# A change to a kernel

A Trainium2 kernel in Tile. Each change is traced through the code before it is run; then its result is given, and at the end why.

## The inputs

From the reference program:

~~~python
D_MODEL = 1024
BATCH = 1
SEQ = 256
DEPTH = 2
D_FF = 2816
CHUNK = 128
A_GROUPS = 4
A_GROUP_CH = 128
A_HALF = A_GROUPS * A_GROUP_CH
N_HEADS = 8
HEAD_DIM = 64
ATT_W = N_HEADS * HEAD_DIM
IDX_HEADS = 8
IDX_DIM = 64
TOPK_MAX = 256
Q_BLOCK = 128
ROPE_THETA = 10000.0
EPS = 1e-6
SPLIT_SIZES = (A_HALF, A_HALF, ATT_W, ATT_W, ATT_W, IDX_HEADS * IDX_DIM, IDX_DIM, IDX_HEADS, D_MODEL, D_MODEL)
SPLIT_POINTS = tuple(int(v) for v in np.cumsum(SPLIT_SIZES)[:-1])
N_IN = int(sum(SPLIT_SIZES))
kernel_name = "hybrid_gmlp_dsa_macaron"
_drawn_inputs = setup_inputs
def setup_inputs(seed: int = 0) -> dict:
    key = jax.random.key(seed)
    ks = jax.random.split(key, 20)
    f32 = jnp.float32
    def nrm(k, shape, scale):
        return jax.random.normal(k, shape, f32) * scale
    def gain(k, shape):
        return 1.0 + 0.05 * jax.random.normal(k, shape, f32)
    return {
        "x": jax.random.normal(ks[0], (BATCH, SEQ, D_MODEL), f32),
        "ffn1_norm": gain(ks[1], (DEPTH, D_MODEL)),
        "ffn1_w_gu": nrm(ks[2], (DEPTH, D_MODEL, 2 * D_FF), D_MODEL ** -0.5),
        "ffn1_w_down": nrm(ks[3], (DEPTH, D_FF, D_MODEL), D_FF ** -0.5),
        "mix_norm": gain(ks[4], (DEPTH, D_MODEL)),
        "w_in": nrm(ks[5], (DEPTH, D_MODEL, N_IN), D_MODEL ** -0.5),
        "b_gate": nrm(ks[6], (DEPTH, 2 * D_MODEL), 0.02),
        "gmlp_ln_g": gain(ks[7], (DEPTH, A_HALF)),
        "gmlp_ln_b": nrm(ks[8], (DEPTH, A_HALF), 0.02),
        "gmlp_w_s": nrm(ks[9], (DEPTH, A_GROUPS, CHUNK, CHUNK), 0.5 * CHUNK ** -0.5),
        "gmlp_b_s": 1.0 + 0.1 * jax.random.normal(ks[10], (DEPTH, A_GROUPS, CHUNK), f32),
        "w_pa": nrm(ks[11], (DEPTH, A_HALF, D_MODEL), A_HALF ** -0.5),
        "w_pb": nrm(ks[12], (DEPTH, ATT_W, D_MODEL), ATT_W ** -0.5),
        "w_out": nrm(ks[13], (DEPTH, D_MODEL, D_MODEL), D_MODEL ** -0.5),
        "ffn2_norm": gain(ks[14], (DEPTH, D_MODEL)),
        "ffn2_w_gu": nrm(ks[15], (DEPTH, D_MODEL, 2 * D_FF), D_MODEL ** -0.5),
        "ffn2_w_down": nrm(ks[16], (DEPTH, D_FF, D_MODEL), D_FF ** -0.5),
        "final_norm": gain(ks[17], (D_MODEL,)),
    }
def setup_inputs(seed=0):
    import zlib
    import numpy as np
    out = dict(_drawn_inputs(seed))
    spreads = {}
    factors = {'b_gate': 8.0, 'gmlp_ln_g': 5.261, 'gmlp_ln_b': 8.0}
    for name, (base, spread) in spreads.items():
        noise = np.random.default_rng([zlib.crc32(name.encode()), seed]).standard_normal(out[name].shape)
        drawn = base * np.exp(spread * noise) if base else spread * noise
        out[name] = __import__('jax').numpy.asarray(drawn.astype(out[name].dtype))
    for name, factor in factors.items():
        out[name] = (out[name] * factor).astype(out[name].dtype)
    return out
~~~

## The kernel

This version passes the check below.

~~~python
from contextlib import ExitStack
import numpy as np
import concourse.bass as bass
import concourse.tile as tile
from concourse import mybir
from concourse.masks import make_identity
from concourse._compat import with_exitstack
F32 = mybir.dt.float32
F32R = mybir.dt.float32r
I32 = mybir.dt.int32
AF = mybir.ActivationFunctionType
OP = mybir.AluOpType
AX = mybir.AxisListType
PSUM = bass.MemoryType.PSUM
P = 128
T = 256
D = 1024
DEPTH = 2
DFF = 2816
FC = DFF // 256
NH = 8
HD = 64
TOPK = 64
GW = 424
EPS = 1e-6
SC_FILL = -3.0e38
SC_TAKEN = -3.4e38
NEG = -1.0e30
IDX_SCALE = float(np.float32(64 ** -0.5) * np.float32(8 ** -0.5))
RAW_BUFS = 4
SPL_BUFS = 6
@with_exitstack
def hybrid_kernel(ctx: ExitStack, tc: tile.TileContext, a: dict, out: bass.AP):
    nc = tc.nc
    V, S, G, PE = nc.vector, nc.scalar, nc.gpsimd, nc.tensor
    const = ctx.enter_context(tc.tile_pool(name="const", bufs=1))
    wraw = ctx.enter_context(tc.tile_pool(name="wraw", bufs=RAW_BUFS))
    wspl = ctx.enter_context(tc.tile_pool(name="wspl", bufs=SPL_BUFS))
    keep = ctx.enter_context(tc.tile_pool(name="keep", bufs=1))
    work = ctx.enter_context(tc.tile_pool(name="work", bufs=2))
    psum = ctx.enter_context(tc.tile_pool(name="psum", bufs=2, space=PSUM))
    def bank(tag, bufs):
        return psum.tile([P, 512], F32, name=tag, tag=tag, bufs=bufs)
    X = [keep.tile([P, D], F32, name=f"x{t}") for t in range(2)]
    specs = []
    for l in range(DEPTH):
        def ffn(f):
            def gu(j):
                for q in range(4):
                    specs.append((a[f"gu{f}"][l, j, q], 2, 512))
            def dn(j):
                for kk in range(2):
                    specs.append((a[f"dn{f}"][l, 2 * j + kk], 1, 1024))
            for j in range(FC):
                gu(j)
                if j:
                    dn(j - 1)
            dn(FC - 1)
        ffn(1)
        for kind, c in PROJ:
            for q in range(4):
                if kind == "w":
                    specs.append((a["win"][l, c, q], 2, 512))
                else:
                    specs.append((a["wg"][l, c, q], 2, GW))
        for k in range(4):
            specs.append((a["pa"][l, k], 1, 1024))
        for k in range(4):
            specs.append((a["pb"][l, k], 1, 1024))
        for k in range(8):
            specs.append((a["wo"][l, k], 1, 1024))
        ffn(2)
    raws, wts = {}, {}
    state = {"dma": 0, "split": 0, "use": 0}
    def issue_dma():
        n = state["dma"]
        if n >= len(specs):
            return
        src, k, w = specs[n]
        r = wraw.tile([P, 1024], F32, name="raw", tag="raw")
        nc.sync.dma_start(r[:, :k * w], src)
        raws[n] = r
        state["dma"] = n + 1
    def issue_split():
        n = state["split"]
        if n >= len(specs):
            return
        while state["dma"] <= n:
            issue_dma()
        _, k, w = specs[n]
        r = raws.pop(n)
        hi = wspl.tile([P, 1024], F32R, name="hi", tag="hi")
        lo = wspl.tile([P, 1024], F32R, name="lo", tag="lo")
        m = k * w
        S.copy(hi[:, :m], r[:, :m])
        V.tensor_tensor(lo[:, :m], r[:, :m], hi[:, :m].bitcast(F32), OP.subtract)
        wts[n] = (hi[:, :m].rearrange("p (k w) -> p k w", k=k),
                  lo[:, :m].rearrange("p (k w) -> p k w", k=k))
        state["split"] = n + 1
        issue_dma()
    def take(count):
        n = state["use"]
        state["use"] = n + count
        while state["split"] < n + count:
            issue_split()
        return list(range(n, n + count))
    def done(n):
        wts.pop(n)
        issue_split()
    for t in range(2):
        for h in range(2):
            nc.sync.dma_start(X[t][:, h * 512:(h + 1) * 512], a["x"][t, :, h * 512:(h + 1) * 512])
    gains = const.tile([P, 3 * DEPTH, 8], F32, name="gains")
    nc.sync.dma_start(gains, a["gains"])
    for _ in range(RAW_BUFS):
        issue_dma()
    ident = const.tile([P, P], F32, name="ident")
    make_identity(nc, ident)
    cs = const.tile([P, 2, 2, HD], F32, name="cs")
    nc.scalar.dma_start(cs, a["rope"])
    def bcast(dst, src):
        nc.scalar.dma_start(dst, bass.AP(tensor=src.tensor, offset=src.offset, ap=[[0, P]] + [list(x) for x in src.ap]))
    def rsqrt(dst, v, scale, tag):
        m = work.tile([P, 1], F32, name="rs_m", tag="rs_m")
        V.tensor_scalar(m, v, scale, EPS, op0=OP.mult, op1=OP.add)
        sh = work.tile([P, 1], I32, name="rs_s", tag="rs_s")
        V.tensor_scalar(sh, m.bitcast(I32), 1, None, op0=OP.logical_shift_right)
        y = work.tile([P, 1], F32, name="rs_y", tag="rs_y")
        V.tensor_scalar(y.bitcast(I32), sh, -1.0, 1597463007.0, op0=OP.mult, op1=OP.add)
        for i in range(3):
            u = work.tile([P, 1], F32, name="rs_u", tag="rs_u")
            V.scalar_tensor_tensor(u, y, m, y, op0=OP.mult, op1=OP.mult)
            V.tensor_scalar(u, u, -0.5, 1.5, op0=OP.mult, op1=OP.add)
            V.tensor_tensor(dst if i == 2 else y, y, u, OP.mult)
    rstd = [None, None]
    xhi, xlo = [None, None], [None, None]
    def stats(t):
        junk = work.tile([P, D], mybir.dt.bfloat16, name="junk", tag="junk", bufs=1)
        ss = work.tile([P, 1], F32, name="ss", tag="ss")
        S.activation(junk, X[t], AF.Square, accum_out=ss)
        rstd[t] = work.tile([P, 1], F32, name="rstd", tag="rstd", bufs=4)
        rsqrt(rstd[t], ss, 1.0 / D, "x")
    def new_xT(t):
        xhi[t] = keep.tile([P, 8, P], F32R, name=f"xhi{t}", tag=f"xhi{t}")
        xlo[t] = keep.tile([P, 8, P], F32R, name=f"xlo{t}", tag=f"xlo{t}")
    def xT_half(t, h, src, gain):
        tr = bank("tr", 2)
        for i in range(4):
            PE.transpose(tr[:, i * P:(i + 1) * P], src[:, h * 512 + i * P:h * 512 + (i + 1) * P], ident)
        if gain is None:
            v = tr.rearrange("p (k q) -> p k q", k=4)
            S.copy(xhi[t][:, 4 * h:4 * h + 4, :], v)
            V.tensor_tensor(xlo[t][:, 4 * h:4 * h + 4, :], v,
                            xhi[t][:, 4 * h:4 * h + 4, :].bitcast(F32), OP.subtract)
            return
        for i in range(4):
            k = 4 * h + i
            g = gains[:, gain, k:k + 1]
            S.activation(xhi[t][:, k, :], tr[:, i * P:(i + 1) * P], AF.Copy, scale=g)
            V.scalar_tensor_tensor(xlo[t][:, k, :], tr[:, i * P:(i + 1) * P], g,
                                   xhi[t][:, k, :].bitcast(F32), op0=OP.mult, op1=OP.subtract)
    def mm3(dst, shi, slo, whi, wlo, start, stop):
        PE.matmul(dst, shi, whi, start=start, stop=False)
        PE.matmul(dst, shi, wlo, start=False, stop=False)
        PE.matmul(dst, slo, whi, start=False, stop=stop)
    hooks = []
    def run_hooks():
        todo = hooks[:]
        hooks.clear()
        for f in todo:
            f()
    def proj(tiles, t, w, last, mid=True):
        ps = bank("acc", 2)
        for q, n in enumerate(tiles):
            whi, wlo = wts[n]
            for kk in range(2):
                k = 2 * q + kk
                mm3(ps[:, :w], xhi[t][:, k, :], xlo[t][:, k, :], whi[:, kk, :], wlo[:, kk, :],
                    k == 0, k == 7)
            if last:
                done(n)
            if q == 1 and mid:
                run_hooks()
        return ps
    def ffn_sub(l, f, gain_next):
        acc = [[None, None], [None, None]]
        hT = {}
        def h_evac(j, t, ps):
            sg = work.tile([P, 256], F32, name="sg", tag="sg")
            S.activation(sg, ps[:, :256], AF.Silu, scale=rstd[t])
            h = work.tile([P, 256], F32, name="h", tag="h", bufs=3)
            V.scalar_tensor_tensor(h, ps[:, 256:], rstd[t], sg, op0=OP.mult, op1=OP.mult)
            return h
        def h_trans(j, t, h):
            tr = bank("tr", 2)
            for i in range(2):
                PE.transpose(tr[:, i * P:(i + 1) * P], h[:, i * P:(i + 1) * P], ident)
            hh = work.tile([P, 2, P], F32R, name="hh", tag="hh", bufs=4)
            hl = work.tile([P, 2, P], F32R, name="hl", tag="hl", bufs=4)
            v = tr[:, :256].rearrange("p (k q) -> p k q", k=2)
            S.copy(hh, v)
            V.tensor_tensor(hl, v, hh.bitcast(F32), OP.subtract)
            hT[j, t] = (hh, hl)
        def down(j, t, tiles, last):
            hh, hl = hT[j, t]
            for n2 in range(2):
                if j == 0:
                    acc[t][n2] = bank("dn", 4)
                for kk in range(2):
                    whi, wlo = wts[tiles[kk]]
                    c = slice(n2 * 512, (n2 + 1) * 512)
                    mm3(acc[t][n2], hh[:, kk, :], hl[:, kk, :], whi[:, 0, c], wlo[:, 0, c],
                        j == 0 and kk == 0, False)
            if last:
                for kk in range(2):
                    done(tiles[kk])
        for j in range(FC):
            tiles = take(4)
            h0 = h_evac(j, 0, proj(tiles, 0, 512, False))
            h1 = h_evac(j, 1, proj(tiles, 1, 512, True))
            h_trans(j, 0, h0)
            if j == 0:
                hooks.append(lambda h1=h1: h_trans(0, 1, h1))
                continue
            if j < FC - 1:
                dt = take(2)
                down(j - 1, 0, dt, False)
                h_trans(j, 1, h1)
                down(j - 1, 1, dt, True)
        dt = take(4)
        js = (FC - 2, FC - 1)
        def tail(t, n2, pre=None):
            for idx, j in enumerate(js):
                hh, hl = hT[j, t]
                for kk in range(2):
                    n = dt[2 * idx + kk]
                    whi, wlo = wts[n]
                    c = slice(n2 * 512, (n2 + 1) * 512)
                    mm3(acc[t][n2], hh[:, kk, :], hl[:, kk, :], whi[:, 0, c], wlo[:, 0, c],
                        False, idx == 1 and kk == 1)
                    if t == 1 and n2 == 1:
                        done(n)
                if pre is not None and idx == 0:
                    pre()
        tail(0, 0, pre=lambda: h_trans(FC - 1, 1, h1))
        residual(0, 0, acc[0][0], 0.5)
        tail(0, 1)
        residual(0, 1, acc[0][1], 0.5)
        if gain_next is not None:
            new_xT(0)
        tail(1, 0, pre=None if gain_next is None else lambda: xT_half(0, 0, X[0], gain_next))
        residual(1, 0, acc[1][0], 0.5)
        if gain_next is not None:
            xT_half(0, 1, X[0], gain_next)
        stats(0)
        tail(1, 1)
        residual(1, 1, acc[1][1], 0.5)
        stats(1)
        if gain_next is not None:
            hooks.append(lambda: next_t1(gain_next))
    def next_t1(gain):
        new_xT(1)
        xT_half(1, 0, X[1], gain)
        xT_half(1, 1, X[1], gain)
    def residual(t, n2, ps, scale):
        c = slice(n2 * 512, (n2 + 1) * 512)
        V.scalar_tensor_tensor(X[t][:, c], ps, scale, X[t][:, c], op0=OP.mult, op1=OP.add)
    def mixer(l):
        bs = work.tile([P, 4], F32, name="bs", tag="bs", bufs=1)
        nc.scalar.dma_start(bs, a["bs"][l])
        ws = work.tile([P, 4, P], F32, name="ws", tag="ws", bufs=1)
        nc.scalar.dma_start(ws, a["ws"][l])
        G.affine_select(ws, ws, pattern=[[0, 4], [1, P]], compare_op=OP.is_ge, fill=0.0, base=0,
                        channel_multiplier=-1)
        lng = work.tile([P, 512], F32, name="lng", tag="lng", bufs=1)
        bcast(lng, a["lng"][l])
        lnb = work.tile([P, 512], F32, name="lnb", tag="lnb", bufs=1)
        bcast(lnb, a["lnb"][l])
        qT = keep.tile([P, 4, T], F32, name="qT", tag="qT")
        kT = keep.tile([P, 4, T], F32, name="kT", tag="kT")
        qiT = keep.tile([P, 4, T], F32, name="qiT", tag="qiT")
        kiT = keep.tile([P, T], F32, name="kiT")
        vv = keep.tile([P, 2, 512], F32, name="vv")
        uu = keep.tile([P, 2, 512], F32, name="uu")
        gg = keep.tile([P, 2, 2048], F32, name="gg", tag="gg")
        wi = keep.tile([P, 2, 8], F32, name="wi")
        vn = [None, None]
        def rope(dst, src, t, heads, copies=1):
            w = heads * HD
            C = cs[:, t, 0, :]
            Sn = cs[:, t, 1, :]
            v = src.rearrange("p (h d) -> p h d", d=HD)
            t1 = work.tile([P, 512], F32, name="rp1", tag="rp1", bufs=1)
            t2 = work.tile([P, 512], F32, name="rp2", tag="rp2", bufs=2)
            a1 = t1[:, :w].rearrange("p (h d) -> p h d", d=HD)
            a2 = t2[:, :w].rearrange("p (h d) -> p h d", d=HD)
            V.scalar_tensor_tensor(a1, v, rstd[t], C[:, None, :].to_broadcast([P, heads, HD]),
                                   op0=OP.mult, op1=OP.mult)
            for h in range(2):
                o = slice(32 * h, 32 * h + 32)
                i = slice(32 - 32 * h, 64 - 32 * h)
                V.scalar_tensor_tensor(a2[:, :, o], v[:, :, i], rstd[t],
                                       Sn[:, None, o].to_broadcast([P, heads, 32]),
                                       op0=OP.mult, op1=OP.mult)
            if copies == 1:
                V.tensor_tensor(dst, t1[:, :w], t2[:, :w], OP.add)
            else:
                V.tensor_tensor(dst, t1[:, None, :w].to_broadcast([P, copies, w]),
                                t2[:, None, :w].to_broadcast([P, copies, w]), OP.add)
        def headsT(dst, src, t):
            tr = bank("tr", 2)
            for i in range(4):
                PE.transpose(tr[:, i * P:(i + 1) * P], src[:, i * P:(i + 1) * P], ident)
            S.copy(dst[:, :, t * P:(t + 1) * P], tr.rearrange("p (k q) -> p k q", k=4))
        def kiTrans(src, t):
            tr = bank("tr", 2)
            PE.transpose(tr[:, :P], src, ident)
            S.copy(kiT[:, t * P:(t + 1) * P], tr[:, :P])
        def gates(c, t, ps, bias):
            lo = max(0, GW * c - 72)
            hi = GW * c + 352
            o = lo - (GW * c - 72)
            V.scalar_tensor_tensor(gg[:, t, lo:hi], ps[:, o:GW], rstd[t], bias[:, o:GW],
                                   op0=OP.mult, op1=OP.add)
        sel = [None, None]
        def index_scores(t):
            n = (t + 1) * P
            banks = [bank("dn", 4) for _ in range(4 if t else 2)]
            rr = []
            for g in range(len(banks) // 2):
                per = 4 if t == 0 else 2
                for i in range(per):
                    for par in range(2):
                        pair = g * per + i
                        PE.matmul(banks[2 * g + par][:, i * n:(i + 1) * n],
                                  qiT[64 * par:64 * par + 64, pair, t * P:(t + 1) * P],
                                  kiT[64 * par:64 * par + 64, :n], start=True, stop=True)
            for b, bk in enumerate(banks):
                r = work.tile([P, 512], F32, name="rr", tag="b2", bufs=4)
                S.activation(r, bk, AF.Relu)
                rr.append(r)
            sc = work.tile([P, T], F32, name="sc", tag="sc")
            first = True
            for h in range(NH):
                pair, par = divmod(h, 2)
                per = 4 if t == 0 else 2
                g, i = divmod(pair, per)
                src = rr[2 * g + par][:, i * n:(i + 1) * n]
                if first:
                    V.tensor_scalar(sc[:, :n], src, wi[:, t, h:h + 1], None, op0=OP.mult)
                else:
                    V.scalar_tensor_tensor(sc[:, :n], src, wi[:, t, h:h + 1], sc[:, :n],
                                           op0=OP.mult, op1=OP.add)
                first = False
            V.tensor_scalar(sc[:, :n], sc[:, :n], IDX_SCALE, None, op0=OP.mult)
            wk = work.tile([P, T], F32, name="wk", tag="wk")
            G.affine_select(wk[:, :n], sc[:, :n], pattern=[[-1, n]], compare_op=OP.is_ge, fill=SC_FILL,
                            base=t * P, channel_multiplier=1)
            for r in range(TOPK // 8):
                m8 = work.tile([P, 8], F32, name="m8", tag="m8")
                V.max(m8, wk[:, :n])
                V.match_replace(wk[:, :n], m8, wk[:, :n], SC_TAKEN)
            V.tensor_scalar(wk[:, :n], wk[:, :n], -3.2e38, NEG, op0=OP.is_gt, op1=OP.mult)
            sel[t] = keep.tile([P, T], F32, name=f"sel{t}")
            G.affine_select(sel[t][:, :n], wk[:, :n], pattern=[[-1, n]], compare_op=OP.is_ge, fill=NEG,
                            base=t * P, channel_multiplier=1)
        probs = [None, None]
        rden = [None, None]
        def attn_scores(t):
            n = (t + 1) * P
            per = 4 if t == 0 else 2
            banks = [bank("dn", 4) for _ in range(8 // per)]
            for g in range(len(banks) // 2):
                for i in range(per):
                    for par in range(2):
                        pair = g * per + i
                        PE.matmul(banks[2 * g + par][:, i * n:(i + 1) * n],
                                  qT[64 * par:64 * par + 64, pair, t * P:(t + 1) * P],
                                  kT[64 * par:64 * par + 64, pair, :n], start=True, stop=True)
            pr = keep.tile([P, NH, n], F32, name=f"pr{t}")
            mx = work.tile([P, NH], F32, name="mx", tag="mx")
            den = work.tile([P, NH], F32, name="den", tag="den")
            nb = len(banks)
            for b, bk in enumerate(banks):
                g, par = divmod(b, 2)
                s = work.tile([P, per, n], F32, name="satt", tag="b2", bufs=4)
                V.scalar_tensor_tensor(s, bk.rearrange("p (h n) -> p h n", h=per), HD ** -0.5,
                                       sel[t][:, None, :n].to_broadcast([P, per, n]),
                                       op0=OP.mult, op1=OP.add)
                V.tensor_reduce(mx[:, b * per:(b + 1) * per], s, AX.X, OP.max, negate=True)
                for i in range(per):
                    e = b * per + i
                    h = 2 * (g * per + i) + par
                    S.activation(pr[:, h, :], s[:, i, :], AF.Exp, bias=mx[:, e:e + 1],
                                 accum_out=den[:, h:h + 1])
            rden[t] = keep.tile([P, NH], F32, name=f"rden{t}")
            V.reciprocal(rden[t], den)
            probs[t] = pr
        oo = [None, None]
        def attn_out(t):
            pr = probs[t]
            pv = bank("dn", 4)
            jobs = [(h, s) for h in range(NH) for s in range(t + 1)]
            for b in range(0, len(jobs), 4):
                tr = bank("tr", 2)
                for i, (h, s) in enumerate(jobs[b:b + 4]):
                    PE.transpose(tr[:, i * P:(i + 1) * P], pr[:, h, s * P:(s + 1) * P], ident)
                pT = work.tile([P, 4, P], F32, name="pT", tag="b2", bufs=4)
                S.copy(pT, tr.rearrange("p (k q) -> p k q", k=4))
                for i, (h, s) in enumerate(jobs[b:b + 4]):
                    PE.matmul(pv[:, h * HD:(h + 1) * HD], pT[:, i, :], vv[:, s, h * HD:(h + 1) * HD],
                              start=(s == 0), stop=(s == t))
            o = work.tile([P, 512], F32, name="oo", tag="oo")
            V.tensor_tensor(o.rearrange("p (h d) -> p h d", d=HD), pv.rearrange("p (h d) -> p h d", d=HD),
                            rden[t][:, :, None].to_broadcast([P, NH, HD]), OP.mult)
            oo[t] = o
        def splitT(dhi, dlo, src, t):
            tr = bank("tr", 2)
            for i in range(4):
                PE.transpose(tr[:, i * P:(i + 1) * P], src[:, i * P:(i + 1) * P], ident)
            v = tr.rearrange("p (k q) -> p k q", k=4)
            S.copy(dhi, v)
            V.tensor_tensor(dlo, v, dhi.bitcast(F32), OP.subtract)
        opT = {}
        def operandT(key, src, t):
            if t == 0:
                tags = ("qT", "kT") if key == "gm" else ("ooh", "ool")
                opT[key] = [keep.tile([P, 2, 4, P], F32R, name=f"{key}{x}", tag=tags[x])
                            for x in range(2)]
            dhi, dlo = (o[:, t] for o in opT[key])
            splitT(dhi, dlo, src, t)
            opT[key, t] = (dhi, dlo)
        def layer_norm(t, ge):
            st = work.tile([P, 6], F32, name="bst", tag="bst")
            V.bn_stats(st, ge)
            mv = work.tile([P, 2], F32, name="bmv", tag="bmv")
            V.bn_aggr(mv, st)
            r = work.tile([P, 1], F32, name="lnr", tag="lnr")
            rsqrt(r, mv[:, 1:2], 1.0, "ln")
            V.scalar_tensor_tensor(ge, ge, mv[:, 0:1], lng, op0=OP.subtract, op1=OP.mult)
            if t == 0:
                both = keep.tile([P, 2, 512], F32, name="vn", tag="qiT")
                vn[0], vn[1] = both[:, 0, :], both[:, 1, :]
            V.scalar_tensor_tensor(vn[t], ge, r, lnb, op0=OP.mult, op1=OP.add)
        gm = [None, None]
        def spatial(t):
            ps = bank("dn", 4)
            for g in range(4):
                PE.matmul(ps[:, g * P:(g + 1) * P], ws[:, g, :], vn[t][:, g * P:(g + 1) * P],
                          start=True, stop=True)
            gm[t] = uu[:, t, :]
            for g in range(4):
                c = slice(g * P, (g + 1) * P)
                V.scalar_tensor_tensor(gm[t][:, c], ps[:, c], bs[:, g:g + 1], uu[:, t, c],
                                       op0=OP.add, op1=OP.mult)
        roped = {}
        def evac(kind, c, t, ps, bias):
            if kind == "g":
                if c == 0:
                    ki = work.tile([P, 2, HD], F32, name="ki", tag="ki")
                    rope(ki, ps[:, :HD], t, 1, copies=2)
                    V.tensor_scalar(wi[:, t, :], ps[:, HD:HD + 8], rstd[t], None, op0=OP.mult)
                    roped["ki", t] = ki
                    hooks.append(lambda: kiTrans(ki.rearrange("p c d -> p (c d)"), t))
                gates(c, t, ps, bias)
                return
            if c in (2, 3, 5):
                dst = {2: qT, 3: kT, 5: qiT}[c]
                r = work.tile([P, 512], F32, name="roped", tag="roped", bufs=3)
                rope(r, ps, t, NH)
                hooks.append(lambda: headsT(dst, r, t))
            elif c == 4:
                S.activation(vv[:, t, :], ps, AF.Copy, scale=rstd[t])
            elif c == 0:
                S.activation(uu[:, t, :], ps, AF.Gelu_apprx_tanh, scale=rstd[t])
                hooks.append(lambda: spatial(t))
                later.append(lambda: operandT("gm", gm[t], t))
            elif c == 1:
                ge = work.tile([P, 512], F32, name="ge", tag="ge")
                S.activation(ge, ps, AF.Gelu_apprx_tanh, scale=rstd[t])
                layer_norm(t, ge)
        later = []
        after = {
            3: lambda: hooks.append(lambda: index_scores(0)),
            4: lambda: hooks.append(lambda: index_scores(1)),
            6: lambda: hooks.append(lambda: attn_scores(0)),
            7: lambda: hooks.append(lambda: attn_scores(1)),
            8: lambda: hooks.append(lambda: attn_out(0)),
            9: lambda: hooks.extend([lambda: operandT("oo", oo[0], 0), lambda: attn_out(1)]),
        }
        for i, (kind, c) in enumerate(PROJ):
            if i in after:
                after[i]()
            tiles = take(4)
            bias = None
            w = 512
            if kind == "g":
                w = GW
                bias = work.tile([P, GW], F32, name="bias", tag="bias")
                bcast(bias, a["bg"][l, c])
            moved, later[:] = later[:], []
            evac(kind, c, 0, proj(tiles, 0, w, False), bias)
            hooks.extend(moved)
            evac(kind, c, 1, proj(tiles, 1, w, True), bias)
        for t in range(2):
            S.activation(gg[:, t, :], gg[:, t, :], AF.Sigmoid)
        def outproj(key, t, n2, tiles, last, ps=None):
            ps = ps or bank("dn", 4)
            dhi, dlo = opT[key, t]
            c = slice(n2 * 512, (n2 + 1) * 512)
            for k in range(4):
                whi, wlo = wts[tiles[k]]
                mm3(ps, dhi[:, k, :], dlo[:, k, :], whi[:, 0, c], wlo[:, 0, c], k == 0, k == 3)
                if last:
                    done(tiles[k])
            return ps
        tiles = take(4)
        for t in range(2):
            for n2 in range(2):
                ps = outproj("gm", t, n2, tiles, t == 1 and n2 == 1)
                c = slice(n2 * 512, (n2 + 1) * 512)
                V.tensor_tensor(gg[:, t, c], ps, gg[:, t, c], OP.mult)
                if t == 0 and n2 == 0:
                    hooks.append(lambda: operandT("oo", oo[1], 1))
                    run_hooks()
        tiles = take(4)
        def merge(t, n2, last):
            ps = outproj("oo", t, n2, tiles, last)
            c = slice(n2 * 512, (n2 + 1) * 512)
            d = slice(1024 + n2 * 512, 1024 + (n2 + 1) * 512)
            V.tensor_tensor(gg[:, t, d], ps, gg[:, t, d], OP.mult)
            V.tensor_tensor(gg[:, t, c], gg[:, t, c], gg[:, t, d], OP.add)
        merge(0, 0, False)
        merge(0, 1, False)
        new_xT(0)
        merge(1, 0, False)
        xT_half(0, 0, gg[:, 0, :], None)
        xT_half(0, 1, gg[:, 0, :], None)
        merge(1, 1, True)
        acc = [[bank("dn", 4) for _ in range(2)] for _ in range(2)]
        def wout(t, n2, ks, tiles, rel, mid=None):
            c = slice(n2 * 512, (n2 + 1) * 512)
            for k, n in zip(ks, tiles):
                whi, wlo = wts[n]
                mm3(acc[t][n2], xhi[t][:, k, :], xlo[t][:, k, :], whi[:, 0, c], wlo[:, 0, c],
                    k == 0, k == 7)
                if rel:
                    done(n)
                if mid is not None and k == ks[1]:
                    mid()
        ta = take(4)
        wout(0, 0, range(4), ta, False)
        def m1():
            new_xT(1)
            xT_half(1, 0, gg[:, 1, :], None)
            xT_half(1, 1, gg[:, 1, :], None)
        wout(0, 1, range(4), ta, False, mid=m1)
        wout(1, 0, range(4), ta, False)
        wout(1, 1, range(4), ta, True)
        tb = take(4)
        wout(0, 0, range(4, 8), tb, False)
        residual(0, 0, acc[0][0], 1.0)
        wout(0, 1, range(4, 8), tb, False)
        residual(0, 1, acc[0][1], 1.0)
        gain = 3 * l + 2
        x0 = xhi[0], xlo[0]
        new_xT(0)
        wout(1, 0, range(4, 8), tb, False, mid=lambda: xT_half(0, 0, X[0], gain))
        residual(1, 0, acc[1][0], 1.0)
        xT_half(0, 1, X[0], gain)
        stats(0)
        wout(1, 1, range(4, 8), tb, True)
        residual(1, 1, acc[1][1], 1.0)
        stats(1)
        hooks.append(lambda: next_t1(gain))
    new_xT(0)
    xT_half(0, 0, X[0], 0)
    xT_half(0, 1, X[0], 0)
    stats(0)
    stats(1)
    hooks.append(lambda: next_t1(0))
    for l in range(DEPTH):
        ffn_sub(l, 1, 3 * l + 1)
        mixer(l)
        if l + 1 == DEPTH:
            fin = keep.tile([P, 4, D], F32, name="fin", tag="gg")
            bcast(fin[:, 0, :], a["fgain"])
        ffn_sub(l, 2, 3 * (l + 1) if l + 1 < DEPTH else None)
    for t in range(2):
        o = fin[:, t + 1, :]
        for n2 in range(2):
            c = slice(n2 * 512, (n2 + 1) * 512)
            V.scalar_tensor_tensor(o[:, c], X[t][:, c], rstd[t], fin[:, 0, c], op0=OP.mult, op1=OP.mult)
            nc.sync.dma_start(out[0, t * P:(t + 1) * P, c], o[:, c])
PROJ = [("g", 0), ("w", 5), ("w", 3), ("w", 2), ("w", 4), ("w", 1), ("w", 0),
        ("g", 1), ("g", 2), ("g", 3), ("g", 4)]
def _rope_tables():
    inv = (np.float32(10000.0) ** (-np.arange(0, HD, 2, dtype=np.float32) / np.float32(HD))).astype(np.float32)
    ang = np.arange(T, dtype=np.float32)[:, None] * inv[None, :]
    c, s = np.cos(ang).astype(np.float32), np.sin(ang).astype(np.float32)
    both = np.stack([np.concatenate([c, c], 1), np.concatenate([-s, s], 1)], 1)
    return np.ascontiguousarray(both.reshape(2, P, 2, HD).transpose(1, 0, 2, 3))
def _layout(i):
    L = DEPTH
    ca = np.ascontiguousarray
    r = {"x": ca(i["x"].reshape(2, P, D))}
    for f in (1, 2):
        g = i[f"ffn{f}_w_gu"].reshape(L, 4, 2, P, 2, FC, 256)
        r[f"gu{f}"] = ca(g.transpose(0, 5, 1, 3, 2, 4, 6)).reshape(L, FC, 4, P, 1024)
        r[f"dn{f}"] = ca(i[f"ffn{f}_w_down"].reshape(L, 22, P, 1024))
    w = i["w_in"]
    a = w[:, :, :3072].reshape(L, 4, 2, P, 6, 512)
    r["win"] = ca(a.transpose(0, 4, 1, 3, 2, 5)).reshape(L, 6, 4, P, 1024)
    a = w[:, :, 3072:].reshape(L, 4, 2, P, 5, GW)
    r["wg"] = ca(a.transpose(0, 4, 1, 3, 2, 5)).reshape(L, 5, 4, P, 2 * GW)
    bg = np.concatenate([np.zeros((L, 72), np.float32), i["b_gate"]], 1)
    r["bg"] = ca(bg.reshape(L, 5, GW))
    r["pa"] = ca(i["w_pa"].reshape(L, 4, P, 1024))
    r["pb"] = ca(i["w_pb"].reshape(L, 4, P, 1024))
    r["wo"] = ca(i["w_out"].reshape(L, 8, P, 1024))
    g = np.stack([i["ffn1_norm"], i["mix_norm"], i["ffn2_norm"]], 1).reshape(3 * L, 8, P)
    r["gains"] = ca(g.transpose(2, 0, 1))
    r["lng"] = ca(i["gmlp_ln_g"])
    r["lnb"] = ca(i["gmlp_ln_b"])
    r["ws"] = ca(i["gmlp_w_s"].transpose(0, 3, 1, 2))
    r["bs"] = ca(i["gmlp_b_s"].transpose(0, 2, 1))
    r["fgain"] = ca(i["final_norm"])
    r["rope"] = _rope_tables()
    return r
def kernel(**inputs):
    import concourse.bacc as _bacc
    from concourse.bass_utils import run_bass_kernel_spmd as _run
    nc = _bacc.Bacc("TRN2", target_bir_lowering=False, num_devices=1)
    arrays, args = {}, {}
    for name, v in _layout({k: np.asarray(v) for k, v in inputs.items()}).items():
        arrays[f"in_{name}_dram"] = v
        args[name] = nc.dram_tensor(f"in_{name}_dram", v.shape, mybir.dt.from_np(v.dtype),
                                    kind="ExternalInput").ap()
    out = nc.dram_tensor("out_0_dram", (1, T, D), F32, kind="ExternalOutput").ap()
    with tile.TileContext(nc) as tc:
        hybrid_kernel(tc, args, out)
    r = _run(nc, [arrays], core_ids=[0])
    return r.results[0]["out_0_dram"]
~~~

## The check

Each version is built for the chip and then run in the instruction-level simulator with its race detector on. The run must end, and the outputs must be finite and agree with the reference within bounds. A version can fail by a data race, a semaphore race, a deadlock, NaN or inf, wrong values, a read of memory that it has not written, or a refusal by the build. The simulator fills memory that was never written with NaN and refuses most reads of bytes that still belong to an earlier tile. Tile gives a tile its slot at its first write; tiles of one tag take their slots in the order in which the code first writes them, while other ready work may be reordered; a deadlock over slots is found when the kernel is built.

## Change 1, to the kernel above

~~~diff
--- before.py
+++ after.py
@@ -11,6 +11,7 @@
 AF = mybir.ActivationFunctionType
 OP = mybir.AluOpType
 AX = mybir.AxisListType
+ET = mybir.EngineType
 PSUM = bass.MemoryType.PSUM
 P = 128
 T = 256
@@ -26,7 +27,9 @@
 SC_FILL = -3.0e38
 SC_TAKEN = -3.4e38
 NEG = -1.0e30
+RSQRT_GUESS = float(0x5F3759DF - 2 ** 31 - 2 ** 22)
 IDX_SCALE = float(np.float32(64 ** -0.5) * np.float32(8 ** -0.5))
+WARM = 24
 RAW_BUFS = 4
 SPL_BUFS = 6
 @with_exitstack
@@ -70,6 +73,7 @@
         for k in range(8):
             specs.append((a["wo"][l, k], 1, 1024))
         ffn(2)
+    load = nc.sync.dma_start
     raws, wts = {}, {}
     state = {"dma": 0, "split": 0, "use": 0}
     def issue_dma():
@@ -78,10 +82,18 @@
             return
         src, k, w = specs[n]
         r = wraw.tile([P, 1024], F32, name="raw", tag="raw")
-        nc.sync.dma_start(r[:, :k * w], src)
+        if n == 0:
+            for b in range(k):
+                load_x(b, 0)
+                load(r[:, b * w:(b + 1) * w], src[:, b * w:(b + 1) * w])
+        else:
+            load(r[:, :k * w], src)
+        if n == 1:
+            load_x(0, 1)
+            load_x(1, 1)
         raws[n] = r
         state["dma"] = n + 1
-    def issue_split():
+    def issue_split(before=None):
         n = state["split"]
         if n >= len(specs):
             return
@@ -92,8 +104,12 @@
         hi = wspl.tile([P, 1024], F32R, name="hi", tag="hi")
         lo = wspl.tile([P, 1024], F32R, name="lo", tag="lo")
         m = k * w
-        S.copy(hi[:, :m], r[:, :m])
-        V.tensor_tensor(lo[:, :m], r[:, :m], hi[:, :m].bitcast(F32), OP.subtract)
+        for b in range(2):
+            c = slice(b * m // 2, (b + 1) * m // 2)
+            if before is not None:
+                before(b)
+            S.copy(hi[:, c], r[:, c])
+            V.tensor_tensor(lo[:, c], r[:, c], hi[:, c].bitcast(F32), OP.subtract)
         wts[n] = (hi[:, :m].rearrange("p (k w) -> p k w", k=k),
                   lo[:, :m].rearrange("p (k w) -> p k w", k=k))
         state["split"] = n + 1
@@ -107,31 +123,29 @@
     def done(n):
         wts.pop(n)
         issue_split()
-    for t in range(2):
-        for h in range(2):
-            nc.sync.dma_start(X[t][:, h * 512:(h + 1) * 512], a["x"][t, :, h * 512:(h + 1) * 512])
+    warm = const.tile([P, P], mybir.dt.bfloat16, name="warm")
+    V.memset(warm, 0.0)
+    table = const.tile([P, 1], F32, name="table")
     gains = const.tile([P, 3 * DEPTH, 8], F32, name="gains")
-    nc.sync.dma_start(gains, a["gains"])
-    for _ in range(RAW_BUFS):
-        issue_dma()
+    nc.scalar.dma_start(gains, a["gains"])
     ident = const.tile([P, P], F32, name="ident")
     make_identity(nc, ident)
+    def load_x(t, h):
+        load(X[t][:, h * 512:(h + 1) * 512], a["x"][t, :, h * 512:(h + 1) * 512])
     cs = const.tile([P, 2, 2, HD], F32, name="cs")
-    nc.scalar.dma_start(cs, a["rope"])
     def bcast(dst, src):
-        nc.scalar.dma_start(dst, bass.AP(tensor=src.tensor, offset=src.offset, ap=[[0, P]] + [list(x) for x in src.ap]))
-    def rsqrt(dst, v, scale, tag):
-        m = work.tile([P, 1], F32, name="rs_m", tag="rs_m")
-        V.tensor_scalar(m, v, scale, EPS, op0=OP.mult, op1=OP.add)
+        load(dst, bass.AP(tensor=src.tensor, offset=src.offset, ap=[[0, P]] + [list(x) for x in src.ap]))
+    def rsqrt(dst, v, scale):
+        h = work.tile([P, 1], F32, name="rs_h", tag="rs_h")
+        G.tensor_scalar(h, v, 0.5 * scale, 0.5 * EPS, op0=OP.mult, op1=OP.add)
         sh = work.tile([P, 1], I32, name="rs_s", tag="rs_s")
-        V.tensor_scalar(sh, m.bitcast(I32), 1, None, op0=OP.logical_shift_right)
+        V.tensor_scalar(sh, h.bitcast(I32), 1, None, op0=OP.logical_shift_right)
         y = work.tile([P, 1], F32, name="rs_y", tag="rs_y")
-        V.tensor_scalar(y.bitcast(I32), sh, -1.0, 1597463007.0, op0=OP.mult, op1=OP.add)
+        G.tensor_scalar(y.bitcast(I32), sh, -1.0, RSQRT_GUESS, op0=OP.mult, op1=OP.add)
+        u = work.tile([P, 1], F32, name="rs_u", tag="rs_u")
         for i in range(3):
-            u = work.tile([P, 1], F32, name="rs_u", tag="rs_u")
-            V.scalar_tensor_tensor(u, y, m, y, op0=OP.mult, op1=OP.mult)
-            V.tensor_scalar(u, u, -0.5, 1.5, op0=OP.mult, op1=OP.add)
-            V.tensor_tensor(dst if i == 2 else y, y, u, OP.mult)
+            G.scalar_tensor_tensor(u, y, h, y, op0=OP.mult, op1=OP.mult)
+            G.scalar_tensor_tensor(dst if i == 2 else y, u, 1.5, y, op0=OP.subtract, op1=OP.mult)
     rstd = [None, None]
     xhi, xlo = [None, None], [None, None]
     def stats(t):
@@ -139,26 +153,34 @@
         ss = work.tile([P, 1], F32, name="ss", tag="ss")
         S.activation(junk, X[t], AF.Square, accum_out=ss)
         rstd[t] = work.tile([P, 1], F32, name="rstd", tag="rstd", bufs=4)
-        rsqrt(rstd[t], ss, 1.0 / D, "x")
+        rsqrt(rstd[t], ss, 1.0 / D)
     def new_xT(t):
         xhi[t] = keep.tile([P, 8, P], F32R, name=f"xhi{t}", tag=f"xhi{t}")
         xlo[t] = keep.tile([P, 8, P], F32R, name=f"xlo{t}", tag=f"xlo{t}")
-    def xT_half(t, h, src, gain):
-        tr = bank("tr", 2)
+    def xT_trans(t, h, src, tr=None):
+        tr = tr or bank("tr", 2)
         for i in range(4):
             PE.transpose(tr[:, i * P:(i + 1) * P], src[:, h * 512 + i * P:h * 512 + (i + 1) * P], ident)
+        return tr
+    def xT_split(t, k, tr, gain, parts=(0, 1)):
+        g = gains[:, gain, k:k + 1]
+        v = tr[:, (k % 4) * P:(k % 4 + 1) * P]
+        if 0 in parts:
+            S.activation(xhi[t][:, k, :], v, AF.Copy, scale=g)
+        if 1 in parts:
+            V.scalar_tensor_tensor(xlo[t][:, k, :], v, g, xhi[t][:, k, :].bitcast(F32),
+                                   op0=OP.mult, op1=OP.subtract)
+    def xT_half(t, h, src, gain):
+        tr = xT_trans(t, h, src)
         if gain is None:
             v = tr.rearrange("p (k q) -> p k q", k=4)
             S.copy(xhi[t][:, 4 * h:4 * h + 4, :], v)
             V.tensor_tensor(xlo[t][:, 4 * h:4 * h + 4, :], v,
                             xhi[t][:, 4 * h:4 * h + 4, :].bitcast(F32), OP.subtract)
             return
-        for i in range(4):
-            k = 4 * h + i
-            g = gains[:, gain, k:k + 1]
-            S.activation(xhi[t][:, k, :], tr[:, i * P:(i + 1) * P], AF.Copy, scale=g)
-            V.scalar_tensor_tensor(xlo[t][:, k, :], tr[:, i * P:(i + 1) * P], g,
-                                   xhi[t][:, k, :].bitcast(F32), op0=OP.mult, op1=OP.subtract)
+        for part in range(2):
+            for k in range(4 * h, 4 * h + 4):
+                xT_split(t, k, tr, gain, (part,))
     def mm3(dst, shi, slo, whi, wlo, start, stop):
         PE.matmul(dst, shi, whi, start=start, stop=False)
         PE.matmul(dst, shi, wlo, start=False, stop=False)
@@ -182,7 +204,7 @@
             if q == 1 and mid:
                 run_hooks()
         return ps
-    def ffn_sub(l, f, gain_next):
+    def ffn_sub(l, f, gain_next, first=None, ahead=None, final=None):
         acc = [[None, None], [None, None]]
         hT = {}
         def h_evac(j, t, ps):
@@ -210,14 +232,23 @@
                     whi, wlo = wts[tiles[kk]]
                     c = slice(n2 * 512, (n2 + 1) * 512)
                     mm3(acc[t][n2], hh[:, kk, :], hl[:, kk, :], whi[:, 0, c], wlo[:, 0, c],
-                        j == 0 and kk == 0, False)
+                        j == 0 and kk == 0, final is not None and (j, t, n2, kk) == (FC - 3, 1, 1, 1))
             if last:
                 for kk in range(2):
                     done(tiles[kk])
         for j in range(FC):
-            tiles = take(4)
-            h0 = h_evac(j, 0, proj(tiles, 0, 512, False))
-            h1 = h_evac(j, 1, proj(tiles, 1, 512, True))
+            if j == 0 and first is not None:
+                p0, p1 = first()
+                h0 = h_evac(j, 0, p0)
+                h1 = h_evac(j, 1, p1)
+                for q in range(4):
+                    done(q)
+            else:
+                if j == FC - 3 and ahead is not None:
+                    ahead()
+                tiles = take(4)
+                h0 = h_evac(j, 0, proj(tiles, 0, 512, False))
+                h1 = h_evac(j, 1, proj(tiles, 1, 512, True))
             h_trans(j, 0, h0)
             if j == 0:
                 hooks.append(lambda h1=h1: h_trans(0, 1, h1))
@@ -229,6 +260,9 @@
                 down(j - 1, 1, dt, True)
         dt = take(4)
         js = (FC - 2, FC - 1)
+        if final is not None:
+            final(acc, hT, dt, lambda: h_trans(FC - 1, 1, h1))
+            return
         def tail(t, n2, pre=None):
             for idx, j in enumerate(js):
                 hh, hl = hT[j, t]
@@ -246,18 +280,15 @@
         residual(0, 0, acc[0][0], 0.5)
         tail(0, 1)
         residual(0, 1, acc[0][1], 0.5)
-        if gain_next is not None:
-            new_xT(0)
-        tail(1, 0, pre=None if gain_next is None else lambda: xT_half(0, 0, X[0], gain_next))
+        new_xT(0)
+        tail(1, 0, pre=lambda: xT_half(0, 0, X[0], gain_next))
         residual(1, 0, acc[1][0], 0.5)
-        if gain_next is not None:
-            xT_half(0, 1, X[0], gain_next)
+        xT_half(0, 1, X[0], gain_next)
         stats(0)
         tail(1, 1)
         residual(1, 1, acc[1][1], 0.5)
         stats(1)
-        if gain_next is not None:
-            hooks.append(lambda: next_t1(gain_next))
+        hooks.append(lambda: next_t1(gain_next))
     def next_t1(gain):
         new_xT(1)
         xT_half(1, 0, X[1], gain)
@@ -265,17 +296,24 @@
     def residual(t, n2, ps, scale):
         c = slice(n2 * 512, (n2 + 1) * 512)
         V.scalar_tensor_tensor(X[t][:, c], ps, scale, X[t][:, c], op0=OP.mult, op1=OP.add)
-    def mixer(l):
+    def mixer_loads(l):
         bs = work.tile([P, 4], F32, name="bs", tag="bs", bufs=1)
-        nc.scalar.dma_start(bs, a["bs"][l])
+        load(bs, a["bs"][l])
         ws = work.tile([P, 4, P], F32, name="ws", tag="ws", bufs=1)
-        nc.scalar.dma_start(ws, a["ws"][l])
+        load(ws, a["ws"][l])
         G.affine_select(ws, ws, pattern=[[0, 4], [1, P]], compare_op=OP.is_ge, fill=0.0, base=0,
                         channel_multiplier=-1)
         lng = work.tile([P, 512], F32, name="lng", tag="lng", bufs=1)
         bcast(lng, a["lng"][l])
         lnb = work.tile([P, 512], F32, name="lnb", tag="lnb", bufs=1)
         bcast(lnb, a["lnb"][l])
+        def load_bias(c):
+            b = work.tile([P, GW], F32, name="bias", tag="bias")
+            bcast(b, a["bg"][l, c])
+            return b
+        return bs, ws, lng, lnb, load_bias, {0: load_bias(0)}
+    def mixer(l, loads):
+        bs, ws, lng, lnb, load_bias, biases = loads
         qT = keep.tile([P, 4, T], F32, name="qT", tag="qT")
         kT = keep.tile([P, 4, T], F32, name="kT", tag="kT")
         qiT = keep.tile([P, 4, T], F32, name="qiT", tag="qiT")
@@ -436,7 +474,7 @@
             mv = work.tile([P, 2], F32, name="bmv", tag="bmv")
             V.bn_aggr(mv, st)
             r = work.tile([P, 1], F32, name="lnr", tag="lnr")
-            rsqrt(r, mv[:, 1:2], 1.0, "ln")
+            rsqrt(r, mv[:, 1:2], 1.0)
             V.scalar_tensor_tensor(ge, ge, mv[:, 0:1], lng, op0=OP.subtract, op1=OP.mult)
             if t == 0:
                 both = keep.tile([P, 2, 512], F32, name="vn", tag="qiT")
@@ -496,8 +534,9 @@
             w = 512
             if kind == "g":
                 w = GW
-                bias = work.tile([P, GW], F32, name="bias", tag="bias")
-                bcast(bias, a["bg"][l, c])
+                bias = biases.pop(c)
+                if c + 1 < 5:
+                    biases[c + 1] = load_bias(c + 1)
             moved, later[:] = later[:], []
             evac(kind, c, 0, proj(tiles, 0, w, False), bias)
             hooks.extend(moved)
@@ -573,25 +612,104 @@
         residual(1, 1, acc[1][1], 1.0)
         stats(1)
         hooks.append(lambda: next_t1(gain))
-    new_xT(0)
-    xT_half(0, 0, X[0], 0)
-    xT_half(0, 1, X[0], 0)
-    stats(0)
-    stats(1)
-    hooks.append(lambda: next_t1(0))
+    def first():
+        with tc.manual_schedule(engines={ET.PE, ET.Activation, ET.DVE}):
+            S.activation(table, warm[:, :1], AF.Silu)
+            wm = bank("dn", 4)
+            def keep_warm(n):
+                for _ in range(n):
+                    PE.matmul(wm[:, :P], warm, warm, start=True, stop=True)
+            keep_warm(WARM)
+            ps = [bank("acc", 2) for _ in range(2)]
+            new_xT(0)
+            new_xT(1)
+            tr = [None, None]
+            issue_dma()
+            for q in range(4):
+                issue_dma()
+                def before(b):
+                    if q == 0:
+                        tr[b] = xT_trans(b, 0, X[b])
+                        keep_warm(7 if b == 0 else 0)
+                    xT_split(0, 2 * q + b, tr[0], 0)
+                    if b:
+                        xT_split(1, 2 * q, tr[1], 0)
+                issue_split(before)
+                xT_split(1, 2 * q + 1, tr[1], 0)
+                whi, wlo = wts[q]
+                for kk in range(2):
+                    for t in range(2):
+                        k = 2 * q + kk
+                        mm3(ps[t], xhi[t][:, k, :], xlo[t][:, k, :], whi[:, kk, :], wlo[:, kk, :],
+                            k == 0, k == 7)
+                        if q == 1 and kk == 0:
+                            tr[t] = xT_trans(t, 1, X[t], bank("dn", 4))
+                if q in (1, 2):
+                    stats(q - 1)
+            load(cs, a["rope"])
+        state["use"] = 4
+        return ps
+    fin = {}
+    def final_load():
+        fin["g"] = keep.tile([P, D], F32, name="fgain", tag="qT")
+        bcast(fin["g"], a["fgain"])
+    def final(acc, hT, tiles, h_last):
+        o = keep.tile([P, 2, D], F32, name="o", tag="gg")
+        s3 = work.tile([P, 4], F32, name="s3", tag="s3", bufs=1)
+        def products(ps, t, c, start, mid=None):
+            n = 0
+            for idx, j in enumerate((FC - 2, FC - 1)):
+                hh, hl = hT[j, t]
+                for kk in range(2):
+                    whi, wlo = wts[tiles[2 * idx + kk]]
+                    mm3(ps, hh[:, kk, :], hl[:, kk, :], whi[:, 0, c], wlo[:, 0, c],
+                        start and n == 0, n == 3)
+                    n += 1
+                if idx == 0 and mid is not None:
+                    mid()
+        def add(t, c, ps):
+            V.scalar_tensor_tensor(X[t][:, c], ps, 0.5, X[t][:, c], op0=OP.mult, op1=OP.add)
+        def square(c, i):
+            S.activation(junk[:, c], X[1][:, c], AF.Square, accum_out=s3[:, i:i + 1])
+        lo, hi, a3, a4 = slice(0, 512), slice(512, 1024), slice(512, 768), slice(768, 1024)
+        products(acc[0][0], 0, lo, False, h_last)
+        add(0, lo, acc[0][0])
+        add(1, hi, acc[1][1])
+        products(acc[0][1], 0, hi, False)
+        add(0, hi, acc[0][1])
+        products(acc[1][0], 1, lo, False)
+        add(1, lo, acc[1][0])
+        stats(0)
+        junk = work.tile([P, D], mybir.dt.bfloat16, name="junk", tag="junk", bufs=1)
+        square(lo, 0)
+        for c in (lo, hi):
+            V.scalar_tensor_tensor(o[:, 0, c], X[0][:, c], rstd[0], fin["g"][:, c], op0=OP.mult, op1=OP.mult)
+            load(out[0, :P, c], o[:, 0, c])
+        G.tensor_tensor(o[:, 1, lo], X[1][:, lo], fin["g"][:, lo], OP.mult)
+        for i, c in ((1, a3), (2, a4)):
+            ps = bank("acc", 2)
+            products(ps[:, :256], 1, c, True)
+            add(1, c, ps[:, :256])
+            square(c, i)
+            V.tensor_tensor(o[:, 1, c], X[1][:, c], fin["g"][:, c], OP.mult)
+            if i == 1:
+                V.tensor_tensor(s3[:, 3:4], s3[:, 0:1], s3[:, 1:2], OP.add)
+        ss = work.tile([P, 1], F32, name="ss", tag="ss")
+        G.tensor_tensor(ss, s3[:, 2:3], s3[:, 3:4], OP.add)
+        r1 = work.tile([P, 1], F32, name="rstd", tag="rstd", bufs=4)
+        rsqrt(r1, ss, 1.0 / D)
+        S.activation(o[:, 1, lo], o[:, 1, lo], AF.Copy, scale=r1)
+        nc.scalar.dma_start(out[0, P:, lo], o[:, 1, lo])
+        V.tensor_scalar(o[:, 1, hi], o[:, 1, hi], r1, None, op0=OP.mult)
+        load(out[0, P:, hi], o[:, 1, hi])
     for l in range(DEPTH):
-        ffn_sub(l, 1, 3 * l + 1)
-        mixer(l)
-        if l + 1 == DEPTH:
-            fin = keep.tile([P, 4, D], F32, name="fin", tag="gg")
-            bcast(fin[:, 0, :], a["fgain"])
-        ffn_sub(l, 2, 3 * (l + 1) if l + 1 < DEPTH else None)
-    for t in range(2):
-        o = fin[:, t + 1, :]
-        for n2 in range(2):
-            c = slice(n2 * 512, (n2 + 1) * 512)
-            V.scalar_tensor_tensor(o[:, c], X[t][:, c], rstd[t], fin[:, 0, c], op0=OP.mult, op1=OP.mult)
-            nc.sync.dma_start(out[0, t * P:(t + 1) * P, c], o[:, c])
+        loads = []
+        ffn_sub(l, 1, 3 * l + 1, None if l else first, lambda: loads.extend(mixer_loads(l)))
+        mixer(l, loads)
+        if l + 1 < DEPTH:
+            ffn_sub(l, 2, 3 * (l + 1))
+        else:
+            ffn_sub(l, 2, None, ahead=final_load, final=final)
 PROJ = [("g", 0), ("w", 5), ("w", 3), ("w", 2), ("w", 4), ("w", 1), ("w", 0),
         ("g", 1), ("g", 2), ("g", 3), ("g", 4)]
 def _rope_tables():
@@ -638,6 +756,7 @@
                                     kind="ExternalInput").ap()
     out = nc.dram_tensor("out_0_dram", (1, T, D), F32, kind="ExternalOutput").ap()
     with tile.TileContext(nc) as tc:
-        hybrid_kernel(tc, args, out)
+        with tc.manual_schedule(engines={ET.SP}):
+            hybrid_kernel(tc, args, out)
     r = _run(nc, [arrays], core_ids=[0])
     return r.results[0]["out_0_dram"]
~~~

### Trace

1. Hunks in order.
- Constants `ET`, `RSQRT_GUESS`, `WARM`.
- `issue_dma`: load 0 goes in halves with the X loads between; load 1 is followed by the second X halves (tag `raw`, 4 slots).
- `issue_split`: two half-width copies and subtracts, with a `before(b)` callback.
- Preamble: new `warm` and `table`; `gains` moves to the ACT queue; `bcast` moves to SP; the prefetch loop goes.
- `rsqrt`: halved operand, mostly on GpSimd.
- `xT_half` is cut into `xT_trans` and `xT_split`.
- `ffn_sub` gains `first`, `ahead`, `final`, and an early stop flag.
- `mixer_loads` leaves the mixer; biases are loaded one ahead.
- `first`, `final_load`, `final` replace the opening and ending.
- SP is scheduled manually throughout; PE, ACT and DVE inside `first`.

2. `rsqrt` sign and constant. `h` is half of m, so its bits are m's minus 2^23, and shifted right by one, 2^22 lower. The old seed 0x5F3759DF - sh(m) becomes 0x5F3759DF - 2^22 - sh(h), as written. The -2^31 sets the sign bit, so y0 is about -1/sqrt(m). The integer sum is about -554214945 - 5.3e8 = -1.08e9, inside int32; fp32 rounding moves it by at most some 64 units, harmless to a seed. Then u = y·h·y ≈ 0.5 and y becomes (u - 1.5)·y: the sign flips each trip. Trip 0 gives plus, trip 1 minus, trip 2 plus into `dst`. Each trip is Newton's step, negated, so the result is positive and as accurate as before.

3. Are its operands legal? `v` is `ss` or `mv[:, 1:2]`, both SBUF; `h`, `sh`, `y`, `u`, `dst` are SBUF work tiles. The Trainium skill's GPSIMD page bars only PSUM here and says ordinary elementwise work is fp32. The shift stays on `V`. Whether the builder accepts `G.scalar_tensor_tensor` is not in the printed lines; that is residual risk.

4. `raw` slots by hand in `first`. The leading `issue_dma()` loads 0. q=0: load 1, split 0, load 2. q=1: load 3, split 1, load 4 (slot of 0, already split). q=2: load 5 (slot of 1), split 2, load 6 (slot of 2). q=3: load 7 needs the slot of raw 3, whose split comes later in the code. Does this lock? SP is in order and stops at load 7. Split 3 needs raw 3, loaded earlier, plus X and gains, also earlier. So ACT and DVE reach split 3, free the slot, and SP goes on. Load 8 then needs raw 4, freed by split 4 from `done(0)`; `load(cs, a["rope"])` only waits behind it, and the block reads no `cs`.

5. From there loads run five ahead of splits: split n issues load n+5, which waits on split n+1. Could split n+1 depend on something behind load n+5 on SP? It needs raw n+1 (earlier load) and the `hi`/`lo` slot of n-5. `done(n-4)` triggers split n, so live splits stay at four: 4 after `first`, then one in per one out. The users of n-5 precede `done(n-5)`, and every load they need precedes it on SP. A middle trip: j=1 takes 4..7, its dones split 8..11, `take(2)` uses 8, 9, their dones split 12, 13, and j=2 takes 10..13. No cycle.

6. Biases: `load_bias(c + 1)` during chunk c takes the slot of bias c-1, last read by `gates(c - 1, 1)`, which is earlier in the code. c=4 loads none; the dictionary starts with 0. All weights for that chunk precede this load on SP. `loads.extend` gives six items and `mixer` unpacks six. The layer-1 reloads of `bs`, `ws`, `lng`, `lnb` wait for layer 0's readers, all earlier.

7. `first`, bytes. SP order is x0 half 0, raw 0a, x1 half 0, raw 0b, raw 1, x0 half 1, x1 half 1, raw 2. The transposes with h=0 read only half 0. In q=1, `xT_trans(t, 1, ...)` and `stats(0)` read half 1, written after load 1. Chunks split: q=0 gives k=0,1 for both tiles; q=1 gives 2,3; q=2 gives 4,5 from the new `tr[t]` with k%4 = 0,1; q=3 gives 6,7. Each is written before its `mm3`. `tr[t]` is replaced after `xT_split(1, 3, ...)` has read the old one.

8. PSUM in `first`: tr 2, acc 2, dn 3 (`wm` and two transposes), inside 2+2+4 = 8 banks. The two `ps` groups sit in separate banks, so `first_mm` of one does not clear the other. `wm` is never read. On the fixed order, every PE/ACT/DVE wait points to an earlier line or to GpSimd, which is free to run. `warm` is set by `V.memset` before its reads; `gains` and `ident` before theirs.

9. `ffn_sub` after `first`: `state["use"] = 4`, split = 4, and `done(0..3)` follow both `h_evac` calls. `xhi[1]` is made inside, so the dropped hook leaves nothing unset.

10. Half-width splits: m=1024 gives 512+512; m=848 gives 424+424. Both halves cover all that the matmuls read.

11. `final`: does every product enter once? The loop runs `down` to FC-3. `acc[1][1]` gets stop at (FC-3, 1, 1, 1), its last product, and is added to X[1] hi. The rest of tile 1 hi comes through two `acc` banks of 256 columns, each with start on its first matmul and stop at n=3. `acc[0][0]`, `acc[0][1]`, `acc[1][0]` continue with start False. `hT[FC-1, 1]` comes from `h_last` at mid of the first product; four `hh` tiles are live with four slots.

12. `final`, statistics. `s3` columns 0, 1, 2 cover lo, a3, a4 once X[1] there is complete; column 3 is 0+1; `ss` adds 2. `o[:, 1, lo]` is X·g then scaled by `r1`; hi likewise. Tile 0 uses `rstd[0]` after both its adds. All four output quarters are stored. `fgain` takes tag `qT` (4096 bytes, the same size) after `gm` is consumed and `o` fits in `gg`.

13. Space, in bytes. Before: wraw and wspl 65536, keep 85120, const 1728, work 59552; total 211936. Added: `warm` 256, `table` 32, `s3` 32, giving 212256. `rs_h` replaces `rs_m`. The Trainium skill's SBUF page gives about 208 KiB, here about 212,800, so about 550 bytes remain.

14. Engine legality of the rest: `G.tensor_tensor` in `final` touches X, `fin["g"]`, `s3`, `o`, all SBUF. `S.activation` with `scale=r1` takes a [P,1] operand. `tr or bank(...)` tests a tile's truth value; nothing printed makes that false.

15. Weighing: the riskiest new access is load n+5 into a slot freed only by a later split on an in-order SP queue. It closes because `issue_split` n+1 needs only earlier loads and tiles already consumed at `done`. The sign trick closes by the three flips. Remaining doubt is the builder's acceptance of GpSimd operations and the small space margin. The forecast is a pass.

Verdict before the run: it passes the check (chance of passing: 82 in 100).

### Result

The version was refused by the build.

~~~text
ValueError: I-227: Engine Pool is invalid for TensorScalarPtr instruction. Must be DVE. A scalar_tensor_tensor runs only on the Vector engine (DVE), and the compiler refuses the program. Use nc.vector.scalar_tensor_tensor
  line 241, in ffn_sub: p0, p1 = first()
  line 648, in first: stats(q - 1)
  line 156, in stats: rsqrt(rstd[t], ss, 1.0 / D)
  line 147, in rsqrt: G.scalar_tensor_tensor(u, y, h, y, op0=OP.mult, op1=OP.mult)
~~~

## Trying a fix

The build message I-227 says that a `scalar_tensor_tensor` runs only on the Vector engine and refuses Pool for it. Its call chain runs from `stats(q - 1)` in `first` into `rsqrt`, at `G.scalar_tensor_tensor(u, y, h, y, op0=OP.mult, op1=OP.mult)`. The change moved this operation from `V` to `G`, and the next line of the loop has the same slip. Step 3 of the trace left exactly this acceptance open. The two earlier `G.tensor_scalar` lines with immediates were traced without refusal. A repair must compute y·h·y and (u - 1.5)·y with forms that GpSimd takes. Moving both to `V` would also do, but the change set out to run the loop on GpSimd, so `G.tensor_tensor` and immediate `G.tensor_scalar` serve better. No other `G.scalar_tensor_tensor` is printed.

~~~diff
--- before.py
+++ after.py
@@ -145,6 +145,8 @@
         u = work.tile([P, 1], F32, name="rs_u", tag="rs_u")
         for i in range(3):
-            G.scalar_tensor_tensor(u, y, h, y, op0=OP.mult, op1=OP.mult)
-            G.scalar_tensor_tensor(dst if i == 2 else y, u, 1.5, y, op0=OP.subtract, op1=OP.mult)
+            G.tensor_tensor(u, y, h, OP.mult)
+            G.tensor_tensor(u, u, y, OP.mult)
+            G.tensor_scalar(u, u, 1.5, None, op0=OP.subtract)
+            G.tensor_tensor(dst if i == 2 else y, u, y, OP.mult)
     rstd = [None, None]
     xhi, xlo = [None, None], [None, None]
~~~

The four operations form the same products in the same order, so three sign flips still take the negative seed to a positive result. All operands are `[P, 1]` fp32 in SBUF, and no tile is added, so the space total stays. The in-place updates of `u` name identical elements. Remaining risk lies in what the refusal hid: the nested manual schedules, the in-order SP queue and the tight SBUF margin. A pass is more likely than not. Chance of passing: 80 in 100.

The patched version passed the check.

The run confirms the whole patch for the check; it was not run on a chip. The patch cures the refusal and keeps the Newton loop on GpSimd, with no ordering added. It gives up the fused form: each trip issues four GpSimd instructions where the change had two, so the loop of each `rsqrt` issues twelve in place of six. The risks that the forecast named in the schedules, the SP queue and the space did not fail the check.

## Why change 1 failed

The rule comes from the message: `scalar_tensor_tensor` exists on the Vector engine alone, wherever its operands lie. In the kernel before the change each use of it, those in `rsqrt` included, was issued on `V`, and that protected these lines. A `G.tensor_tensor` or a `G.tensor_scalar` with immediates does not fall under this rule, as the passing run shows.

On a chip. The build refuses this version, so no program exists and nothing reaches a chip.

The trace in hindsight. Step 3 went wrong. It asked "Are its operands legal?", checked that the tiles lie in SBUF, and did not settle whether the operation exists on that engine. It took the PSUM bar as the only bar, though it did name `G.scalar_tensor_tensor`, and then left it as "residual risk", which step 15 outweighed.

The printed code gave a warning. In the earlier kernel every `scalar_tensor_tensor` is a `V.` call, while the `G.` calls are `affine_select`. The Trainium skill's VectorE page names `scalar_tensor_tensor` among the instructions it treats, and its GPSIMD page speaks of `tensor_tensor`, `memset`, `tensor_copy` and `iota` on that engine. Together they made the new `G.` lines the riskiest part of the diff, ahead of the load order that step 15 chose.

Step 5 stands: with `SPL_BUFS = 6`, split n+1, of which it speaks, reuses the `hi`/`lo` slot of n-5. The figures of step 13 add up to its 212256. The sign argument of step 2 stands and carries over to the patched version, where each trip still computes (u - 1.5)·y.

To carry over. When a change moves an operation from `nc.vector` to `nc.gpsimd`, check that this operation exists on the new engine as well as that its operands lie in memory the engine can reach. `scalar_tensor_tensor` is refused on GpSimd, while `tensor_tensor` and `tensor_scalar` with immediates built there in this kernel.
